# A change to a kernel

A Trainium2 kernel in Tile for eight cores. Each change is traced through the code before it is run; then its result is given, and at the end why.

## The inputs

From the reference program:

~~~python
D_MODEL = 1024
BATCH = 1
SEQ = 1024
DEPTH = 1
HEAD_DIM = 64
SWA_Q_HEADS = 8
SWA_KV_HEADS = 2
SWA_GROUP = SWA_Q_HEADS // SWA_KV_HEADS
WINDOW = 128
SWA_BLOCK = 128
DIFF_HEADS = 4
DIFF_QBLOCK = 128
ROPE_THETA = 10000.0
N_EXPERTS = 32
TOP_K = 4
D_FF = D_MODEL
SWIGLU_LIMIT = 7.0
SWIGLU_ALPHA = 1.702
MOE_BLOCK = 128
RMS_EPS = 1e-5
SWA_Q_W = SWA_Q_HEADS * HEAD_DIM
SWA_KV_W = SWA_KV_HEADS * HEAD_DIM
DIFF_QK_W = DIFF_HEADS * 2 * HEAD_DIM
DIFF_V_W = DIFF_HEADS * 2 * HEAD_DIM
IN_SPLITS = (SWA_Q_W, SWA_KV_W, SWA_KV_W, DIFF_QK_W, DIFF_QK_W, DIFF_V_W, D_MODEL, D_MODEL)
IN_WIDTH = sum(IN_SPLITS)
kernel_name = "hybrid_swa_sink_diffattn_gated_moe"
_drawn_inputs = setup_float32
def setup_float32(seed: int = 0) -> dict:
    key = jax.random.key(0)
    ks = jax.random.split(key, 22)
    n = lambda k, shape, s: jax.random.normal(k, shape, jnp.float32) * s
    L, D, E, F = DEPTH, D_MODEL, N_EXPERTS, D_FF
    return {
        "x": n(ks[0], (BATCH, SEQ, D), 1.0),
        "attn_norm_g": 1.0 + n(ks[1], (L, D), 0.01),
        "w_in": n(ks[2], (L, D, IN_WIDTH), D ** -0.5),
        "b_in": n(ks[3], (L, IN_WIDTH), 0.02),
        "swa_sinks": n(ks[4], (L, SWA_Q_HEADS), 0.5),
        "diff_lambda_q1": n(ks[5], (L, HEAD_DIM), 0.1),
        "diff_lambda_k1": n(ks[6], (L, HEAD_DIM), 0.1),
        "diff_lambda_q2": n(ks[7], (L, HEAD_DIM), 0.1),
        "diff_lambda_k2": n(ks[8], (L, HEAD_DIM), 0.1),
        "diff_subln_g": 1.0 + n(ks[9], (L, 2 * HEAD_DIM), 0.01),
        "w_swa_out": n(ks[10], (L, SWA_Q_W, D), SWA_Q_W ** -0.5),
        "w_diff_out": n(ks[11], (L, DIFF_V_W, D), DIFF_V_W ** -0.5),
        "w_o": n(ks[12], (L, D, D), D ** -0.5),
        "ffn_norm_g": 1.0 + n(ks[13], (L, D), 0.01),
        "router_w": n(ks[14], (L, D, E), D ** -0.5),
        "router_b": n(ks[15], (L, E), 0.01),
        "w1": n(ks[16], (L, E, D, 2 * F), D ** -0.5),
        "b1": n(ks[17], (L, E, 2 * F), 0.01),
        "w2": n(ks[18], (L, E, F, D), F ** -0.5),
        "b2": n(ks[19], (L, E, D), 0.01),
        "final_norm_g": 1.0 + n(ks[20], (D,), 0.01),
    }
def setup_float32(seed=0):
    import zlib
    import numpy as np
    out = dict(_drawn_inputs(seed))
    spreads = {}
    factors = {'swa_sinks': 7.391,
     'diff_lambda_q1': 29.08,
     'diff_subln_g': 7.894,
     'b1': 8.0,
     'b2': 46.537,
     'final_norm_g': 200.0,
     'ffn_norm_g': 2.922,
     'router_b': 8.872}
    for name, (base, spread) in spreads.items():
        noise = np.random.default_rng([zlib.crc32(name.encode()), seed]).standard_normal(out[name].shape)
        drawn = base * np.exp(spread * noise) if base else spread * noise
        out[name] = __import__('jax').numpy.asarray(drawn.astype(out[name].dtype))
    for name, factor in factors.items():
        out[name] = (out[name] * factor).astype(out[name].dtype)
    return out
def setup_inputs():
    return {k: jnp.asarray(v).astype(jnp.bfloat16) for k, v in setup_float32(0).items()}
~~~

## The kernel

This version passes the check below.

~~~python
import math
import ml_dtypes
import numpy as np
import concourse.bass as bass
from concourse import mybir
F32 = mybir.dt.float32
BF16 = mybir.dt.bfloat16
FP16 = mybir.dt.float16
U32 = mybir.dt.uint32
I32 = mybir.dt.int32
ACT = mybir.ActivationFunctionType
ALU = mybir.AluOpType
AX = mybir.AxisListType
SEQ = 1024
D = 1024
NT = 8
EPS = 1e-5
NE = 8
NEG = -1.0e30
GROUPS = [list(range(8))]
def input_shard_spec():
    ax = ("core_a", "core_b", "hbm")
    return {
        "w1": (None, ax[:2], None, None),
        "b1": (None, ax[:2], None),
        "w2": (None, ax[:2], ax[2], None),
    }
def _tables():
    pos = np.arange(SEQ, dtype=np.float32)
    inv = 10000.0 ** (-np.arange(0, 64, 2, dtype=np.float32) / 64)
    ang = pos[:, None] * inv[None, :].astype(np.float32)
    c, s = np.cos(ang).T, np.sin(ang).T
    c64 = np.concatenate([c, c], 0)
    s64 = np.concatenate([-s, s], 0)
    tab = np.stack([np.concatenate([c64, c64], 0), np.concatenate([s64, s64], 0)], 1)
    return tab.astype(np.float16)
def _bf_consts():
    i = np.arange(128)
    ident = np.eye(128)
    perm = np.zeros((128, 128))
    for m in range(128):
        g, r = divmod(m, 64)
        perm[g * 64 + (r + 32) % 64, m] = 1.0
    mprev = np.where(i[None, :] > i[:, None], 0.0, NEG)
    mcur = np.where(i[None, :] <= i[:, None], 0.0, NEG)
    tri = (i[:, None] < i[None, :]).astype(np.float64)
    ones = np.ones((128, 128))
    iota = np.broadcast_to(np.arange(128)[None, :], (128, 128))
    return np.concatenate([ident, perm, mprev, mcur, tri, ones, iota], 1).astype(ml_dtypes.bfloat16)
def _f_consts():
    p = np.arange(128)[:, None]
    thr = np.broadcast_to(np.array([128.0 * j for j in range(NT)] + [1e9])[None, :], (128, NT + 1))
    tokid = np.arange(NT)[None, :] * 128 + p
    return np.concatenate([thr, tokid, p, SEQ + p, -(SEQ + p)], 1).astype(np.float32)
def kernel(tc, ins, outs):
    nc = tc.nc
    out = outs[0]
    pid = nc.partition_id()
    x_d = ins["x"][0]
    w_in = ins["w_in"][0]
    b_in = ins["b_in"]
    tab_d = nc.inline_tensor(_tables(), name="rope_tab")
    cst_d = nc.inline_tensor(_bf_consts(), name="bf_consts")
    tok_d = nc.inline_tensor(_f_consts(), name="f_consts")
    hdram = nc.dram_tensor("h_all", [SEQ, D], BF16)
    hmine = nc.dram_tensor("h_mine", [128, D], BF16)
    ydram = nc.dram_tensor("y_part", [SEQ + 128, D], BF16)
    from contextlib import ExitStack
    with ExitStack() as stk:
        cp = stk.enter_context(tc.sbuf_pool(name="consts", bufs=1))
        wp = stk.enter_context(tc.sbuf_pool(name="wexp", bufs=1))
        ps = stk.enter_context(tc.psum_pool(name="ps", bufs=2))
        def psA():
            return ps.tile([128, 1024], F32, name="psA", tag="A")
        def psB():
            return ps.tile([128, 1024], BF16, name="psB", tag="B")
        def psC(shape):
            return ps.tile(shape, F32, name="psC", tag="C")
        cst = cp.tile([128, 7 * 128], BF16, name="cst")
        nc.scalar.dma_start(out=cst[:], in_=cst_d[:, :])
        ident = cst[:, 0:128]
        perm = cst[:, 128:256]
        mpc = cst[:, 256:512]
        mcur = cst[:, 384:512]
        tri = cst[:, 512:640]
        ones = cst[:, 640:768]
        iota = cst[:, 768:896]
        fc = cp.tile([128, 2 * NT + 4], F32, name="fc")
        nc.scalar.dma_start(out=fc[:], in_=tok_d[:, :])
        thr = fc[:, 0 : NT + 1]
        tokid = fc[:, NT + 1 : 2 * NT + 1]
        prow = fc[:, 2 * NT + 1 : 2 * NT + 2]
        dum = fc[:, 2 * NT + 2 : 2 * NT + 3]
        ndum = fc[:, 2 * NT + 3 : 2 * NT + 4]
        mhalf = cp.tile([128, 8], F32, name="mhalf")
        nc.vector.memset(mhalf[:], -0.5)
        x2 = cp.tile([128, D], F32, name="x2")
        gall = cp.tile([128, NT, 32], F32, name="gall")
        def rstd_of(pool, ssq, n, width, name):
            v = pool.tile([128, width], F32, name=name + "v")
            nc.vector.tensor_scalar(v[:], ssq, 1.0 / n, EPS, op0=ALU.mult, op1=ALU.add)
            r = pool.tile([128, width], F32, name=name + "r")
            nc.gpsimd.tensor_tensor(r[:], v[:], mhalf[:, 0:width], op=ALU.pow)
            return r
        half = pid % 2
        w1t, w2t = [None] * NE, [None] * NE
        def load_expert(pool, e):
            w1t[e] = pool.tile([128, 8, 1024], BF16, name=f"w1_{e}", tag=f"w1_{e % 6}")
            w2t[e] = pool.tile([128, 4, 1024], BF16, name=f"w2_{e}", tag=f"w2_{e % 6}")
            for i in range(2):
                nc.sync.dma_start(
                    out=w1t[e][:, :, i * 512 : (i + 1) * 512],
                    in_=ins["w1"][0, e][:, bass.ds(i * 1024 + half * 512, 512)].rearrange("(k p) c -> p k c", p=128),
                )
            nc.sync.dma_start(out=w2t[e][:], in_=ins["w2"][0, e].rearrange("(k p) c -> p k c", p=128))
        b1f = cp.tile([128, 8, NE], F32, name="b1f")
        with ExitStack() as fstk:
            fp = fstk.enter_context(tc.sbuf_pool(name="front", bufs=1))
            astk = fstk.enter_context(ExitStack())
            ap = astk.enter_context(tc.sbuf_pool(name="attn", bufs=1))
            wk = astk.enter_context(tc.sbuf_pool(name="work", bufs=2))
            gat = ap.tile([128, D], BF16, name="gat")
            nc.scalar.dma_start(out=gat[:], in_=ins["attn_norm_g"][0].partition_broadcast(128))
            wq = ap.tile([128, 8, 128], BF16, name="wq")
            wkk = ap.tile([128, 8, 128], BF16, name="wkk")
            wv = ap.tile([128, 8, 192], BF16, name="wv")
            def wcols(off, n):
                return w_in[:, bass.ds(off, n)].rearrange("(k p) c -> p k c", p=128)
            xs = []
            for t in range(NT):
                xt = wk.tile([128, D], BF16, name="xt", tag="xt", bufs=4)
                nc.sync.dma_start(out=xt[:], in_=x_d[t * 128 : (t + 1) * 128, :])
                xs.append(xt)
            nc.sync.dma_start(out=wq[:, :, 0:64], in_=wcols(768 + pid * 64, 64))
            nc.sync.dma_start(out=wq[:, :, 64:128], in_=wcols(pid * 64, 64))
            nc.sync.dma_start(out=wkk[:, :, 0:64], in_=wcols(1280 + pid * 64, 64))
            nc.sync.dma_start(out=wkk[:, :, 64:128], in_=wcols(512 + (pid // 4) * 64, 64))
            nc.sync.dma_start(out=wv[:, :, 0:128], in_=wcols(1792 + (pid // 2) * 128, 128))
            nc.sync.dma_start(out=wv[:, :, 128:192], in_=wcols(640 + (pid // 4) * 64, 64))
            bqk = fp.tile([128, 2], BF16, name="bqk")
            bcol = b_in.rearrange("a b -> b a")
            with nc.allow_non_contiguous_dma(reason="tiny bias columns"):
                nc.scalar.dma_start(out=bqk[0:64, 0:1], in_=bcol[bass.ds(768 + pid * 64, 64), :])
                nc.scalar.dma_start(out=bqk[64:128, 0:1], in_=bcol[bass.ds(pid * 64, 64), :])
                nc.scalar.dma_start(out=bqk[0:64, 1:2], in_=bcol[bass.ds(1280 + pid * 64, 64), :])
                nc.scalar.dma_start(out=bqk[64:128, 1:2], in_=bcol[bass.ds(512 + (pid // 4) * 64, 64), :])
            bqf = fp.tile([128, 2], F32, name="bqf")
            nc.vector.tensor_scalar(bqf[:, 0:1], bqk[:, 0:1], 0.125, None, op0=ALU.mult)
            nc.vector.tensor_copy(bqf[:, 1:2], bqk[:, 1:2])
            bv = fp.tile([128, 192], BF16, name="bv")
            nc.scalar.dma_start(out=bv[:, 0:128], in_=b_in[0, bass.ds(1792 + (pid // 2) * 128, 128)].partition_broadcast(128))
            nc.scalar.dma_start(out=bv[:, 128:192], in_=b_in[0, bass.ds(640 + (pid // 4) * 64, 64)].partition_broadcast(128))
            tab = ap.tile([128, 2, SEQ], FP16, name="tab")
            nc.scalar.dma_start(out=tab[:], in_=tab_d[:, :, :])
            sink = fp.tile([128, 1], BF16, name="sink")
            nc.scalar.dma_start(out=sink[:], in_=ins["swa_sinks"][0, bass.ds(pid, 1)].partition_broadcast(128))
            sinkf = fp.tile([128, 1], F32, name="sinkf")
            nc.vector.tensor_copy(sinkf[:], sink[:])
            lamv = fp.tile([128, 4, 64], BF16, name="lamv")
            for i, k in enumerate(("diff_lambda_q1", "diff_lambda_q2", "diff_lambda_k1", "diff_lambda_k2")):
                nc.scalar.dma_start(out=lamv[:, i, :], in_=ins[k][0].partition_broadcast(128))
            xl = fp.tile([128, D], BF16, name="xl")
            nc.scalar.dma_start(out=xl[:], in_=x_d[bass.ds(pid * 128, 128), :])
            wg = []
            for i in range(2):
                w = fp.tile([128, 8, D], BF16, name=f"wg{i}", tag="W16", bufs=2)
                nc.sync.dma_start(out=w[:], in_=w_in[:, 2304 + i * D : 2304 + (i + 1) * D].rearrange("(k p) c -> p k c", p=128))
                wg.append(w)
            bg = fp.tile([128, 2048], BF16, name="bg")
            nc.scalar.dma_start(out=bg[:], in_=b_in[0, 2304:4352].partition_broadcast(128))
            gsub = fp.tile([128, 128], BF16, name="gsub")
            nc.scalar.dma_start(out=gsub[:], in_=ins["diff_subln_g"][0].partition_broadcast(128))
            gff = fp.tile([128, D], BF16, name="gff")
            nc.scalar.dma_start(out=gff[:], in_=ins["ffn_norm_g"][0].partition_broadcast(128))
            rwb = fp.tile([128, 8, 32], BF16, name="rwb")
            nc.scalar.dma_start(out=rwb[:], in_=ins["router_w"][0].rearrange("(k p) c -> p k c", p=128))
            rb = fp.tile([128, 32], BF16, name="rb")
            nc.scalar.dma_start(out=rb[:], in_=ins["router_b"][0].partition_broadcast(128))
            b1r = fp.tile([NE, 1024], BF16, name="b1r")
            for i in range(2):
                nc.scalar.dma_start(out=b1r[:, i * 512 : (i + 1) * 512], in_=ins["b1"][0][:, bass.ds(i * 1024 + half * 512, 512)])
            tpb = psB()
            for j in range(8):
                nc.tensor.transpose(tpb[:, j * NE : (j + 1) * NE], b1r[:, j * 128 : (j + 1) * 128], ident[0:NE, 0:NE])
            nc.vector.tensor_copy(b1f[:].rearrange("p j e -> p (j e)"), tpb[:, 0 : 8 * NE])
            nc.vector.tensor_scalar(b1f[:, 4:8, :], b1f[:, 4:8, :], 1.0, None, op0=ALU.add)
            zt = fp.tile([128, D], BF16, name="zt")
            nc.gpsimd.memset(zt[:], 0.0)
            for t in range(9):
                nc.gpsimd.dma_start(out=ydram[t * 128 : (t + 1) * 128, :], in_=zt[:])
            for e in range(3):
                load_expert(wp, e)
            lp = fp.tile([128, 2, 64], F32, name="lp")
            nc.vector.tensor_tensor(lp[:], lamv[:, 0:2, :], lamv[:, 2:4, :], op=ALU.mult)
            ls = fp.tile([128, 2], F32, name="ls")
            nc.vector.tensor_reduce(ls[:], lp[:], axis=AX.X, op=ALU.add)
            le = fp.tile([128, 2], F32, name="le")
            nc.scalar.activation(le[:], ls[:], ACT.Exp)
            lam_init = 0.8 - 0.6 * math.exp(0.0)
            nlam = fp.tile([128, 1], F32, name="nlam")
            nc.vector.tensor_tensor(nlam[:], le[:, 1:2], le[:, 0:1], op=ALU.subtract)
            nc.vector.tensor_scalar(nlam[:], nlam[:], -lam_init, None, op0=ALU.add)
            hT = ap.tile([128, 8, SEQ], BF16, name="hT")
            for t in range(NT):
                sq = wk.tile([128, D], BF16, name="sq", tag="sq", bufs=1)
                ss = wk.tile([128, 1], F32, name="ss", tag="ss")
                nc.scalar.activation(sq[:], xs[t][:], ACT.Square, accum_out=ss[:])
                r = rstd_of(wk, ss[:], D, 1, "n1")
                xn = wk.tile([128, D], BF16, name="xn", tag="xn")
                nc.vector.scalar_tensor_tensor(xn[:], xs[t][:], r[:, 0:1], gat[:], op0=ALU.mult, op1=ALU.mult)
                tp = psB()
                for k in range(8):
                    nc.tensor.transpose(tp[:, k * 128 : (k + 1) * 128], xn[:, k * 128 : (k + 1) * 128], ident)
                nc.any.tensor_copy(hT[:, :, t * 128 : (t + 1) * 128], tp[:].rearrange("p (k c) -> p k c", k=8))
            V = ap.tile([128, NT, 192], BF16, name="V")
            for t in range(NT):
                pv = psC([128, 192])
                for k in range(8):
                    nc.tensor.matmul(pv[:], lhsT=hT[:, k, t * 128 : (t + 1) * 128], rhs=wv[:, k, :], start=(k == 0), stop=(k == 7))
                nc.vector.tensor_tensor(V[:, t, :], pv[:], bv[:], op=ALU.add)
            qk = []
            for i, w in enumerate((wq, wkk)):
                pa = psA()
                for h in range(2):
                    for k in range(8):
                        nc.tensor.matmul(pa[:, h * 512 : (h + 1) * 512], lhsT=w[:, k, :], rhs=hT[:, k, h * 512 : (h + 1) * 512], start=(k == 0), stop=(k == 7))
                q0 = ap.tile([128, SEQ], BF16, name=f"q0_{i}", tag="q0")
                nc.scalar.activation(q0[:], pa[:], ACT.Identity, bias=bqf[:, i : i + 1], scale=(0.125 if i == 0 else 1.0))
                pr = psA()
                for h in range(2):
                    nc.tensor.matmul(pr[:, h * 512 : (h + 1) * 512], lhsT=perm, rhs=q0[:, h * 512 : (h + 1) * 512], start=True, stop=True)
                qr = ap.tile([128, SEQ], BF16, name=f"qr_{i}")
                for h in range(2):
                    hs = slice(h * 512, (h + 1) * 512)
                    ta = wk.tile([128, 512], F32, name="ta", tag="ta", bufs=1)
                    nc.vector.tensor_tensor(ta[:], q0[:, hs], tab[:, 0, hs], op=ALU.mult)
                    tb = wk.tile([128, 512], F32, name="tb", tag="tb", bufs=1)
                    nc.vector.tensor_tensor(tb[:], pr[:, hs], tab[:, 1, hs], op=ALU.mult)
                    nc.vector.tensor_tensor(qr[:, hs], ta[:], tb[:], op=ALU.add)
                qk.append(qr)
            qT, kT = qk
            hl = fp.tile([128, 8, 128], BF16, name="hl")
            nc.vector.tensor_copy(hl[:], hT[:, :, bass.ds(pid * 128, 128)])
            sg = fp.tile([128, 2048], BF16, name="sg")
            for i in range(2):
                pg = psA()
                for h in range(2):
                    for k in range(8):
                        nc.tensor.matmul(pg[:, h * 512 : (h + 1) * 512], lhsT=hl[:, k, :], rhs=wg[i][:, k, h * 512 : (h + 1) * 512], start=(k == 0), stop=(k == 7))
                for h in range(2):
                    gt = wk.tile([128, 512], F32, name="gt", tag="ta", bufs=1)
                    o = i * 1024 + h * 512
                    nc.vector.tensor_tensor(gt[:], pg[:, h * 512 : (h + 1) * 512], bg[:, o : o + 512], op=ALU.add)
                    nc.scalar.activation(sg[:, o : o + 512], gt[:], ACT.Sigmoid)
            wo = fp.tile([128, 8, D], BF16, name="wo", tag="W16", bufs=2)
            nc.sync.dma_start(out=wo[:], in_=ins["w_o"][0].rearrange("(k p) c -> p k c", p=128))
            wsd = fp.tile([128, 8, D], BF16, name="wsd", tag="W16", bufs=2)
            nc.sync.dma_start(out=wsd[:, 0:4, :], in_=ins["w_swa_out"][0].rearrange("(k p) c -> p k c", p=128))
            nc.sync.dma_start(out=wsd[:, 4:8, :], in_=ins["w_diff_out"][0].rearrange("(k p) c -> p k c", p=128))
            snd = fp.tile([128, NT, 192], BF16, name="snd")
            rcv = fp.tile([128, NT, 192], BF16, name="rcv")
            for n in range(NT):
                kn = (n + 1) * 128
                S = psA()
                for c0 in range(0, kn, 512):
                    c1 = min(kn, c0 + 512)
                    last = c1 == kn
                    nc.tensor.matmul(S[:, c0:c1], lhsT=qT[0:64, n * 128 : (n + 1) * 128], rhs=kT[0:64, c0:c1], start=True, stop=not last)
                    if last:
                        nc.tensor.matmul(S[:, kn - 128 : kn], lhsT=ident, rhs=mcur, start=False, stop=True)
                nm = wk.tile([128, 1], F32, name="nm", tag="nm")
                nc.vector.tensor_reduce(nm[:], S[:, 0:kn], axis=AX.X, op=ALU.max, negate=True)
                P = wk.tile([128, SEQ], BF16, name="P", tag="P")
                rs = wk.tile([128, 1], F32, name="rs", tag="rs")
                nc.scalar.activation(P[:, 0:kn], S[:, 0:kn], ACT.Exp, bias=nm[:, 0:1], accum_out=rs[:])
                ri = wk.tile([128, 1], F32, name="ri", tag="ri")
                nc.vector.reciprocal(ri[:], rs[:])
                tp = psB()
                for j in range(n + 1):
                    nc.tensor.transpose(tp[:, j * 128 : (j + 1) * 128], P[:, j * 128 : (j + 1) * 128], ident)
                PT = wk.tile([128, SEQ], BF16, name="PT", tag="PT")
                nc.any.tensor_copy(PT[:, 0:kn], tp[:, 0:kn])
                po = psC([128, 128])
                for j in range(n + 1):
                    nc.tensor.matmul(po[:], lhsT=PT[:, j * 128 : (j + 1) * 128], rhs=V[:, j, 0:128], start=(j == 0), stop=(j == n))
                nc.vector.tensor_scalar(snd[:, n, 0:128], po[:], ri[:, 0:1], None, op0=ALU.mult)
                k0 = 128 if n == 0 else 0
                S2 = psC([128, 256])
                nc.tensor.matmul(S2[:, k0:256], lhsT=qT[64:128, n * 128 : (n + 1) * 128], rhs=kT[64:128, n * 128 - 128 + k0 : n * 128 + 128], start=True, stop=False)
                nc.tensor.matmul(S2[:, k0:256], lhsT=ident, rhs=mpc[:, k0:256], start=False, stop=True)
                m2 = wk.tile([128, 1], F32, name="m2", tag="m2")
                nc.vector.tensor_reduce(m2[:], S2[:, k0:256], axis=AX.X, op=ALU.max)
                nm2 = wk.tile([128, 1], F32, name="nm2", tag="nm2")
                nc.vector.tensor_scalar(nm2[:], m2[:], sinkf[:, 0:1], -1.0, op0=ALU.max, op1=ALU.mult)
                P2 = wk.tile([128, 256], BF16, name="P2", tag="P2")
                rs2 = wk.tile([128, 1], F32, name="rs2", tag="rs2")
                nc.scalar.activation(P2[:, k0:256], S2[:, k0:256], ACT.Exp, bias=nm2[:, 0:1], accum_out=rs2[:])
                es = wk.tile([128, 1], F32, name="es", tag="es")
                nc.scalar.activation(es[:], sinkf[:], ACT.Exp, bias=nm2[:, 0:1])
                ri2 = wk.tile([128, 1], F32, name="ri2", tag="ri2")
                nc.vector.tensor_tensor(ri2[:], rs2[:], es[:], op=ALU.add)
                nc.vector.reciprocal(ri2[:], ri2[:])
                tp2 = psB()
                for j in range(k0 // 128, 2):
                    nc.tensor.transpose(tp2[:, j * 128 : (j + 1) * 128], P2[:, j * 128 : (j + 1) * 128], ident)
                PT2 = wk.tile([128, 256], BF16, name="PT2", tag="PT2")
                nc.any.tensor_copy(PT2[:, k0:256], tp2[:, k0:256])
                po2 = psC([128, 64])
                for j in range(k0 // 128, 2):
                    nc.tensor.matmul(po2[:], lhsT=PT2[:, j * 128 : (j + 1) * 128], rhs=V[:, n - 1 + j, 128:192], start=(j == k0 // 128), stop=(j == 1))
                nc.vector.tensor_scalar(snd[:, n, 128:192], po2[:], ri2[:, 0:1], None, op0=ALU.mult)
            with tc.collective(replica_groups=GROUPS, shared_outs=[rcv[:]], sems=1) as cc:
                (rs_,) = cc.sems
                inc = cc.remote_dma_broadcast_einops(rcv[:], snd[:], remote_sem=rs_, rearrange="R P S F -> S P R F")
                cc.wait_inc(rs_, inc, acquire=[rcv[:]])
            astk.close()
            mp = fstk.enter_context(tc.sbuf_pool(name="mixp", bufs=1))
            rd = rcv[:].rearrange("p (h c) f -> p h c f", c=2)
            ob = mp.tile([128, 4, 128], F32, name="ob")
            nc.vector.scalar_tensor_tensor(ob[:], rd[:, :, 1, 0:128], nlam[:, 0:1], rd[:, :, 0, 0:128], op0=ALU.mult, op1=ALU.add)
            obq = mp.tile([128, 4, 128], F32, name="obq")
            nc.vector.tensor_tensor(obq[:], ob[:], ob[:], op=ALU.mult)
            oss = mp.tile([128, 4], F32, name="oss")
            nc.vector.tensor_reduce(oss[:], obq[:], axis=AX.X, op=ALU.add)
            orr = rstd_of(mp, oss[:], 128, 4, "on")
            obn = mp.tile([128, 4, 128], BF16, name="obn")
            gs8 = mp.tile([128, 128], F32, name="gs8")
            nc.vector.tensor_scalar(gs8[:], gsub[:], 1.0 - lam_init, None, op0=ALU.mult)
            for h in range(4):
                nc.vector.scalar_tensor_tensor(obn[:, h, :], ob[:, h, :], orr[:, h : h + 1], gs8[:], op0=ALU.mult, op1=ALU.mult)
            osw = mp.tile([128, 512], BF16, name="osw")
            nc.vector.tensor_copy(osw[:].rearrange("p (r f) -> p r f", r=8), rcv[:, :, 128:192])
            tp = psB()
            for j in range(4):
                nc.tensor.transpose(tp[:, j * 128 : (j + 1) * 128], osw[:, j * 128 : (j + 1) * 128], ident)
                nc.tensor.transpose(tp[:, 512 + j * 128 : 512 + (j + 1) * 128], obn[:, j, :], ident)
            oT = mp.tile([128, 1024], BF16, name="oT")
            nc.vector.tensor_copy(oT[:], tp[:])
            mix = mp.tile([128, 1024], F32, name="mix")
            pya = psA()
            for h in range(2):
                for k in range(4):
                    nc.tensor.matmul(pya[:, h * 512 : (h + 1) * 512], lhsT=oT[:, k * 128 : (k + 1) * 128], rhs=wsd[:, k, h * 512 : (h + 1) * 512], start=(k == 0), stop=(k == 3))
            nc.vector.tensor_tensor(mix[:], pya[:], sg[:, 0:1024], op=ALU.mult)
            pyb = psA()
            for h in range(2):
                for k in range(4):
                    nc.tensor.matmul(pyb[:, h * 512 : (h + 1) * 512], lhsT=oT[:, 512 + k * 128 : 512 + (k + 1) * 128], rhs=wsd[:, 4 + k, h * 512 : (h + 1) * 512], start=(k == 0), stop=(k == 3))
            mxb = mp.tile([128, 1024], F32, name="mxb")
            nc.vector.tensor_tensor(mxb[:], pyb[:], sg[:, 1024:2048], op=ALU.mult)
            mixb = mp.tile([128, 1024], BF16, name="mixb")
            nc.vector.tensor_tensor(mixb[:], mix[:], mxb[:], op=ALU.add)
            tp = psB()
            for k in range(8):
                nc.tensor.transpose(tp[:, k * 128 : (k + 1) * 128], mixb[:, k * 128 : (k + 1) * 128], ident)
            mT = mp.tile([128, 1024], BF16, name="mT")
            nc.vector.tensor_copy(mT[:], tp[:])
            po = psA()
            for h in range(2):
                for k in range(8):
                    nc.tensor.matmul(po[:, h * 512 : (h + 1) * 512], lhsT=mT[:, k * 128 : (k + 1) * 128], rhs=wo[:, k, h * 512 : (h + 1) * 512], start=(k == 0), stop=(k == 7))
            nc.vector.tensor_tensor(x2[:], po[:], xl[:], op=ALU.add)
            sq = mp.tile([128, D], BF16, name="sq", tag="sq")
            ss2 = mp.tile([128, 1], F32, name="ss2")
            nc.scalar.activation(sq[:], x2[:], ACT.Square, accum_out=ss2[:])
            r2 = rstd_of(mp, ss2[:], D, 1, "n2")
            h2f = mp.tile([128, D], F32, name="h2f")
            nc.vector.scalar_tensor_tensor(h2f[:], x2[:], r2[:, 0:1], gff[:], op0=ALU.mult, op1=ALU.mult)
            h2b = mp.tile([128, D], BF16, name="h2b")
            nc.vector.tensor_copy(h2b[:], h2f[:])
            nc.sync.dma_start(out=hmine[:, :], in_=h2b[:])
            identf = mp.tile([128, 128], F32, name="identf")
            nc.vector.tensor_copy(identf[:], ident)
            ptf = psA()
            for k in range(8):
                nc.tensor.transpose(ptf[:, k * 128 : (k + 1) * 128], h2f[:, k * 128 : (k + 1) * 128], identf[:])
            h2T = mp.tile([128, D], F32, name="h2T")
            nc.vector.tensor_copy(h2T[:], ptf[:])
            rwf = mp.tile([128, 8, 32], F32, name="rwf")
            nc.vector.tensor_copy(rwf[:], rwb[:])
            pl = psC([128, 32])
            for k in range(8):
                nc.tensor.matmul(pl[:], lhsT=h2T[:, k * 128 : (k + 1) * 128], rhs=rwf[:, k, :], start=(k == 0), stop=(k == 7))
            lg = mp.tile([128, 32], F32, name="lg")
            nc.vector.tensor_tensor(lg[:], pl[:], rb[:], op=ALU.add)
            t8 = mp.tile([128, 8], F32, name="t8")
            nc.vector.max(t8[:], lg[:])
            nmx = mp.tile([128, 1], F32, name="nmx")
            nc.vector.tensor_scalar(nmx[:], t8[:, 0:1], -1.0, None, op0=ALU.mult)
            ex = mp.tile([128, 32], F32, name="ex")
            nc.scalar.activation(ex[:], lg[:], ACT.Exp, bias=nmx[:, 0:1])
            em = mp.tile([128, 32], F32, name="em")
            es4 = mp.tile([128, 1], F32, name="es4")
            nc.vector.scalar_tensor_tensor(em[:], lg[:], t8[:, 3:4], ex[:], op0=ALU.is_ge, op1=ALU.mult, accum_out=es4[:])
            re4 = mp.tile([128, 1], F32, name="re4")
            nc.vector.reciprocal(re4[:], es4[:])
            G = mp.tile([128, 32], F32, name="G")
            nc.vector.tensor_scalar(G[:], em[:], re4[:, 0:1], None, op0=ALU.mult)
            with tc.collective(replica_groups=GROUPS, shared_outs=[gall[:], hdram[:, :]], sems=2) as cc:
                sa, sb = cc.sems
                ia = cc.remote_dma_broadcast_einops(gall[:], G[:], remote_sem=sa, repeat="R p f -> S p R f")
                ib = cc.remote_dma_broadcast_einops(hdram[:, :].flatten(), hmine[:, :].flatten(), remote_sem=sb, repeat="R c -> S (R c)")
                cc.wait_inc(sa, ia, acquire=[gall[:]])
                cc.wait_inc(sb, ib, acquire=[hdram[:, :]])
            b2s = mp.tile([32, D], BF16, name="b2s")
            nc.scalar.dma_start(out=b2s[:], in_=ins["b2"][0])
            Gb = mp.tile([128, 32], BF16, name="Gb")
            nc.vector.tensor_copy(Gb[:], G[:])
            tpg = psB()
            nc.tensor.transpose(tpg[0:32, 0:128], Gb[:], ident)
            GT = mp.tile([32, 128], BF16, name="GT")
            nc.vector.tensor_copy(GT[:], tpg[0:32, 0:128])
            pb = psA()
            for h in range(2):
                nc.tensor.matmul(pb[:, h * 512 : (h + 1) * 512], lhsT=GT[:], rhs=b2s[:, h * 512 : (h + 1) * 512], start=True, stop=True)
            nc.vector.tensor_tensor(x2[:], x2[:], pb[:], op=ALU.add)
        wp2 = stk.enter_context(tc.sbuf_pool(name="wexp2", bufs=1, reuse_waits="tile"))
        for e in range(3, 6):
            load_expert(wp2, e)
        dp = stk.enter_context(tc.sbuf_pool(name="disp", bufs=1))
        mstk = stk.enter_context(ExitStack())
        mk = mstk.enter_context(tc.sbuf_pool(name="moe", bufs=2))
        g4 = dp.tile([128, NT, NE], F32, name="g4")
        nc.vector.tensor_copy(g4[:], gall[:, :, bass.ds((pid // 2) * NE, NE)])
        mb = dp.tile([128, NT, NE], BF16, name="mb")
        nc.vector.tensor_scalar(mb[:], g4[:], 0.0, None, op0=ALU.is_gt)
        pp = psC([128, NT, NE])
        nc.tensor.matmul(pp[:], lhsT=tri, rhs=mb[:], start=True, stop=False)
        for kt in range(NT - 1):
            n = NT - 1 - kt
            nc.tensor.matmul(pp[:, kt + 1 :, :], lhsT=ones, rhs=mb[:, kt : kt + 1, :].to_broadcast([128, n, NE]), start=False, stop=(kt == NT - 2))
        pc = psC([128, NE])
        for kt in range(NT):
            nc.tensor.matmul(pc[:], lhsT=ones, rhs=mb[:, kt, :], start=(kt == 0), stop=(kt == NT - 1))
        cnt = dp.tile([128, NE], F32, name="cnt")
        nc.vector.tensor_copy(cnt[:], pc[:])
        jb = dp.tile([128, NE, NT], F32, name="jb")
        nc.vector.tensor_tensor(jb[:], cnt[:].unsqueeze(2).to_broadcast([128, NE, NT]), thr[:, 0:NT].unsqueeze(1).to_broadcast([128, NE, NT]), op=ALU.is_gt)
        nbf = dp.tile([128, NE], F32, name="nbf")
        nc.vector.tensor_reduce(nbf[:], jb[:], axis=AX.X, op=ALU.add)
        nbi = dp.tile([128, NE], I32, name="nbi")
        nc.vector.tensor_copy(nbi[:], nbf[:])
        nblk = [nc.values_load(nbi[0:1, e : e + 1], min_val=0, max_val=NT) for e in range(NE)]
        posm = dp.tile([128, NT, NE], F32, name="posm")
        nc.vector.scalar_tensor_tensor(posm[:], pp[:], 1.0, mb[:], op0=ALU.add, op1=ALU.mult)
        nc.vector.tensor_scalar(posm[:], posm[:], -1.0, None, op0=ALU.add)
        NK = NT * NE
        posf = posm[:].rearrange("p t e -> p (t e)")
        ge = dp.tile([128, NK, NT + 1], F32, name="ge")
        nc.vector.tensor_tensor(ge[:], posf.unsqueeze(2).to_broadcast([128, NK, NT + 1]), thr.unsqueeze(1).to_broadcast([128, NK, NT + 1]), op=ALU.is_ge)
        bsum = dp.tile([128, NK], F32, name="bsum")
        nc.vector.tensor_reduce(bsum[:], ge[:, :, 1:NT], axis=AX.X, op=ALU.add)
        rr = dp.tile([128, NK], F32, name="rr")
        nc.vector.scalar_tensor_tensor(rr[:], bsum[:], -128.0, posf, op0=ALU.mult, op1=ALU.add)
        boh = dp.tile([128, NK, NT], F32, name="boh")
        nc.vector.tensor_tensor(boh[:], ge[:, :, 0:NT], ge[:, :, 1 : NT + 1], op=ALU.subtract)
        bv2 = dp.tile([128, NK, NT, 2], FP16, name="bv2")
        nc.vector.tensor_tensor(bv2[:, :, :, 0].rearrange("p (t e) b -> p t (e b)", t=NT), boh[:].rearrange("p (t e) b -> p t (e b)", t=NT), tokid.unsqueeze(2).to_broadcast([128, NT, NE * NT]), op=ALU.mult)
        nc.vector.tensor_tensor(bv2[:, :, :, 1], boh[:], g4[:].rearrange("p t e -> p (t e)").unsqueeze(2).to_broadcast([128, NK, NT]), op=ALU.mult)
        idxg = dp.tile([128, NE, NT], U32, name="idxg")
        idxs = dp.tile([128, NE, NT], U32, name="idxs")
        gate = dp.tile([128, NE, NT], F32, name="gate")
        pi = psC([128, NE, NT, 2])
        val = dp.tile([128, NE, NT], F32, name="val")
        rb_ = dp.tile([128, NT], F32, name="rb_")
        nc.vector.tensor_scalar(rb_[:], thr[:, 0:NT], prow[:, 0:1], None, op0=ALU.add)
        nc.vector.tensor_tensor(val[:], cnt[:].unsqueeze(2).to_broadcast([128, NE, NT]), rb_[:].unsqueeze(1).to_broadcast([128, NE, NT]), op=ALU.is_gt)
        nc.vector.tensor_scalar(val[:], val[:], ndum[:, 0:1], dum[:, 0:1], op0=ALU.mult, op1=ALU.add)
        def index(es):
            for e in es:
                roh = mk.tile([128, NT, 128], BF16, name="roh", tag="roh")
                for kt in range(NT):
                    c = kt * NE + e
                    nc.vector.tensor_scalar(roh[:, kt, :], iota, rr[:, c : c + 1], None, op0=ALU.is_equal)
                for kt in range(NT):
                    nc.tensor.matmul(pi[:, e, :, :], lhsT=roh[:, kt, :], rhs=bv2[:, kt * NE + e, :, :], start=(kt == 0), stop=(kt == NT - 1))
            sl = slice(es[0], es[-1] + 1)
            nc.vector.tensor_copy(idxg[:, sl, :], pi[:, sl, :, 0])
            nc.vector.tensor_tensor(idxs[:, sl, :], pi[:, sl, :, 0], val[:, sl, :], op=ALU.add)
            nc.vector.tensor_copy(gate[:, sl, :], pi[:, sl, :, 1])
        def gather(ix, tag="xg"):
            xgt = mk.tile([128, D], BF16, name="xgt", tag=tag, bufs=2)
            nc.gpsimd.indirect_dma_start(
                out=xgt[:], out_offset=None, in_=hdram[:, :],
                in_offset=bass.IndirectOffsetOnAxis(ap=ix, axis=0),
            )
            return xgt
        def block(e, xgt, gcol, icol):
            xT = mk.tile([128, 8, 128], BF16, name="xT", tag="xT")
            tp = psB()
            for k in range(8):
                nc.tensor.transpose(tp[:, k * 128 : (k + 1) * 128], xgt[:, k * 128 : (k + 1) * 128], ident)
            nc.vector.tensor_copy(xT[:].rearrange("p k c -> p (k c)"), tp[:])
            aT = mk.tile([128, 4, 128], BF16, name="aT", tag="aT")
            for j in range(4):
                pg = psC([128, 2, 128])
                for i in range(2):
                    for k in range(8):
                        nc.tensor.matmul(pg[:, i, :], lhsT=w1t[e][:, k, i * 512 + j * 128 : i * 512 + (j + 1) * 128], rhs=xT[:, k, :], start=(k == 0), stop=(k == 7))
                gc = mk.tile([128, 128], F32, name="gc", tag="gc")
                nc.vector.tensor_scalar(gc[:], pg[:, 0, :], b1f[:, j, e : e + 1], 7.0, op0=ALU.add, op1=ALU.min)
                sgm = mk.tile([128, 128], F32, name="sgm", tag="sgm")
                nc.scalar.activation(sgm[:], gc[:], ACT.Sigmoid, scale=1.702)
                ud = mk.tile([128, 128], F32, name="ud", tag="ud")
                nc.vector.tensor_scalar(ud[:], pg[:, 1, :], b1f[:, 4 + j, e : e + 1], 8.0, op0=ALU.add, op1=ALU.min)
                tt = mk.tile([128, 128], F32, name="tt", tag="tt")
                nc.gpsimd.tensor_tensor(tt[:], gc[:], sgm[:], op=ALU.mult)
                nc.vector.scalar_tensor_tensor(aT[:, j, :], ud[:], -6.0, tt[:], op0=ALU.max, op1=ALU.mult)
            py = psA()
            for h in range(2):
                for k in range(4):
                    nc.tensor.matmul(py[:, h * 512 : (h + 1) * 512], lhsT=aT[:, k, :], rhs=w2t[e][:, k, h * 512 : (h + 1) * 512], start=(k == 0), stop=(k == 3))
            ys = mk.tile([128, D], BF16, name="ys", tag="ys")
            nc.scalar.mul(ys[:], py[:], gcol)
            nc.gpsimd.indirect_dma_start(
                out=ydram[:, :],
                out_offset=bass.IndirectOffsetOnAxis(ap=icol, axis=0),
                in_=ys[:],
                in_offset=None,
                compute_op=ALU.add,
            )
        index([0, 1])
        xg = {}
        for e in (0, 1):
            for b in (0, 1):
                xg[e, b] = gather(idxg[:, e, b : b + 1], f"xg{b}")
        index(list(range(2, NE)))
        for e in range(NE):
            block(e, xg[e, 0], gate[:, e, 0:1], idxs[:, e, 0:1])
            with tc.If(nblk[e] > 1):
                block(e, xg[e, 1], gate[:, e, 1:2], idxs[:, e, 1:2])
                with tc.If(nblk[e] > 2):
                    block(e, gather(idxg[:, e, 2:3], "xg2"), gate[:, e, 2:3], idxs[:, e, 2:3])
                    with tc.For_i(3, nblk[e], 1) as i:
                        cc_ = mk.tile([128, 1], F32, name="cc_", tag="cc_")
                        nc.vector.tensor_copy(cc_[:], gate[:, e, bass.ds(i, 1)])
                        ig = mk.tile([128, 1], U32, name="ig", tag="ig")
                        nc.vector.tensor_copy(ig[:], idxg[:, e, bass.ds(i, 1)])
                        ic = mk.tile([128, 1], U32, name="ic", tag="ic")
                        nc.vector.tensor_copy(ic[:], idxs[:, e, bass.ds(i, 1)])
                        block(e, gather(ig[:], "xg2"), cc_[:, 0:1], ic[:])
            if e < 2:
                load_expert(wp, 6 + e)
            if e + 2 < NE:
                for b in (0, 1):
                    xg[e + 2, b] = gather(idxg[:, e + 2, b : b + 1], f"xg{b}")
        mstk.close()
        ep = stk.enter_context(tc.sbuf_pool(name="fin", bufs=1))
        yr = ep.tile([128, D], BF16, name="yr")
        with tc.collective(replica_groups=GROUPS, shared_outs=[yr[:]], shared_ins=[ydram[0:SEQ, :]], sems=1) as cc:
            (rs_,) = cc.sems
            inc = cc.remote_dma_broadcast_einops(yr[:], ydram[0:SEQ, :], remote_sem=rs_, reduce="R (S p) f -> S p f", op=ALU.add)
            cc.wait_inc(rs_, inc, acquire=[yr[:]], acquire_for_writing=[ydram[0:SEQ, :]])
        nc.vector.tensor_tensor(x2[:], x2[:], yr[:], op=ALU.add)
        sq = ep.tile([128, D], BF16, name="sqf")
        ss3 = ep.tile([128, 1], F32, name="ss3")
        nc.scalar.activation(sq[:], x2[:], ACT.Square, accum_out=ss3[:])
        r3 = rstd_of(ep, ss3[:], D, 1, "n3")
        gfin = ep.tile([128, D], BF16, name="gfin")
        nc.scalar.dma_start(out=gfin[:], in_=ins["final_norm_g"][:].partition_broadcast(128))
        fo = ep.tile([128, D], BF16, name="fo")
        nc.vector.scalar_tensor_tensor(fo[:], x2[:], r3[:, 0:1], gfin[:], op0=ALU.mult, op1=ALU.mult)
        fall = ep.tile([128, NT, D], BF16, name="fall")
        with tc.collective(replica_groups=GROUPS, shared_outs=[fall[:]], sems=1) as cc:
            (rs_,) = cc.sems
            inc = cc.remote_dma_broadcast_einops(fall[:], fo[:], remote_sem=rs_, repeat="R p f -> S p R f")
            cc.wait_inc(rs_, inc, acquire=[fall[:]])
        nc.sync.dma_start(out=out[0].rearrange("(r p) f -> p r f", p=128), in_=fall[:])
~~~

## The check

Each version is built for the chip and then run in the instruction-level simulator with its race detector on. The run must end, and the outputs must be finite and agree with the reference within bounds. A version can fail by a data race, a semaphore race, a deadlock, NaN or inf, wrong values, a read of memory that it has not written, or a refusal by the build. The simulator fills memory that was never written with NaN and refuses most reads of bytes that still belong to an earlier tile. Tile gives a tile its slot at its first write; tiles of one tag take their slots in the order in which the code first writes them, while other ready work may be reordered; a deadlock over slots is found when the kernel is built. The race detector takes semaphore waits and drains, with what follows from them, as order. Queue order serves between TensorE's matmuls and transposes, except in the row-tile case below; on another engine it does not order a compute instruction's write after an earlier compute instruction's read, whatever the distance. It also counts as data races, when nothing orders them, two engines on one PSUM bank and 32-partition quadrant, reads included; two matmuls from different row tiles of one tiling mode into one bank and quadrant; and two Pool instructions in which different Q7 cores both read or both write the same 16 partitions, the cores being counted from each operand's start partition. A wait on an engine's compute instruction covers its earlier compute instructions. Most reads of SBUF or PSUM bytes last written under another tensor's name are refused, padding included.

## Change 1, to the kernel above

~~~diff
--- before.py
+++ after.py
@@ -485,15 +485,21 @@
                 in_offset=bass.IndirectOffsetOnAxis(ap=ix, axis=0),
             )
             return xgt
-        def block(e, xgt, gcol, icol):
-            xT = mk.tile([128, 8, 128], BF16, name="xT", tag="xT")
+        def up(xgt, tag):
+            xT = mk.tile([128, 8, 128], BF16, name="xT", tag=tag, bufs=1 if "xT2_" in tag else 2)
             tp = psB()
             for k in range(8):
                 nc.tensor.transpose(tp[:, k * 128 : (k + 1) * 128], xgt[:, k * 128 : (k + 1) * 128], ident)
-            nc.vector.tensor_copy(xT[:].rearrange("p k c -> p (k c)"), tp[:])
+            xf = xT[:].rearrange("p k c -> p (k c)")
+            nc.vector.tensor_copy(xf[:, 0:512], tp[:, 0:512])
+            nc.scalar.copy(xf[:, 512:1024], tp[:, 512:1024])
+            return xT
+        def first(e, xT):
             aT = mk.tile([128, 4, 128], BF16, name="aT", tag="aT")
             for j in range(4):
-                pg = psC([128, 2, 128])
+                if j % 2 == 0:
+                    pgg = psC([128, 2, 2, 128])
+                pg = pgg[:, j % 2, :, :]
                 for i in range(2):
                     for k in range(8):
                         nc.tensor.matmul(pg[:, i, :], lhsT=w1t[e][:, k, i * 512 + j * 128 : i * 512 + (j + 1) * 128], rhs=xT[:, k, :], start=(k == 0), stop=(k == 7))
@@ -504,14 +510,17 @@
                 ud = mk.tile([128, 128], F32, name="ud", tag="ud")
                 nc.vector.tensor_scalar(ud[:], pg[:, 1, :], b1f[:, 4 + j, e : e + 1], 8.0, op0=ALU.add, op1=ALU.min)
                 tt = mk.tile([128, 128], F32, name="tt", tag="tt")
-                nc.gpsimd.tensor_tensor(tt[:], gc[:], sgm[:], op=ALU.mult)
-                nc.vector.scalar_tensor_tensor(aT[:, j, :], ud[:], -6.0, tt[:], op0=ALU.max, op1=ALU.mult)
+                nc.vector.scalar_tensor_tensor(tt[:], ud[:], -6.0, gc[:], op0=ALU.max, op1=ALU.mult)
+                nc.gpsimd.tensor_tensor(aT[:, j, :], tt[:], sgm[:], op=ALU.mult)
+            return aT
+        def second(e, aT, gcol, icol):
             py = psA()
-            for h in range(2):
-                for k in range(4):
+            for k in range(4):
+                for h in range(2):
                     nc.tensor.matmul(py[:, h * 512 : (h + 1) * 512], lhsT=aT[:, k, :], rhs=w2t[e][:, k, h * 512 : (h + 1) * 512], start=(k == 0), stop=(k == 3))
             ys = mk.tile([128, D], BF16, name="ys", tag="ys")
-            nc.scalar.mul(ys[:], py[:], gcol)
+            nc.scalar.mul(ys[:, 0:512], py[:, 0:512], gcol)
+            nc.vector.tensor_scalar(ys[:, 512:1024], py[:, 512:1024], gcol, None, op0=ALU.mult)
             nc.gpsimd.indirect_dma_start(
                 out=ydram[:, :],
                 out_offset=bass.IndirectOffsetOnAxis(ap=icol, axis=0),
@@ -519,31 +528,49 @@
                 in_offset=None,
                 compute_op=ALU.add,
             )
-        index([0, 1])
-        xg = {}
-        for e in (0, 1):
-            for b in (0, 1):
-                xg[e, b] = gather(idxg[:, e, b : b + 1], f"xg{b}")
-        index(list(range(2, NE)))
-        for e in range(NE):
-            block(e, xg[e, 0], gate[:, e, 0:1], idxs[:, e, 0:1])
-            with tc.If(nblk[e] > 1):
-                block(e, xg[e, 1], gate[:, e, 1:2], idxs[:, e, 1:2])
-                with tc.If(nblk[e] > 2):
-                    block(e, gather(idxg[:, e, 2:3], "xg2"), gate[:, e, 2:3], idxs[:, e, 2:3])
-                    with tc.For_i(3, nblk[e], 1) as i:
+        def col(tab, e, b):
+            return tab[:, e, b : b + 1]
+        NS = 5
+        def more(e, b, xT):
+            xg_n = gather(col(idxg, e, b + 1), "xg2") if b + 1 < NS else None
+            aT = first(e, xT)
+            xT_n = up(xg_n, f"xT2_{b}") if b + 1 < NS else None
+            second(e, aT, col(gate, e, b), col(idxs, e, b))
+            with tc.If(nblk[e] > b + 1):
+                if b + 1 < NS:
+                    more(e, b + 1, xT_n)
+                else:
+                    with tc.For_i(NS, nblk[e], 1) as i:
                         cc_ = mk.tile([128, 1], F32, name="cc_", tag="cc_")
                         nc.vector.tensor_copy(cc_[:], gate[:, e, bass.ds(i, 1)])
                         ig = mk.tile([128, 1], U32, name="ig", tag="ig")
                         nc.vector.tensor_copy(ig[:], idxg[:, e, bass.ds(i, 1)])
                         ic = mk.tile([128, 1], U32, name="ic", tag="ic")
                         nc.vector.tensor_copy(ic[:], idxs[:, e, bass.ds(i, 1)])
-                        block(e, gather(ig[:], "xg2"), cc_[:, 0:1], ic[:])
+                        aT = first(e, up(gather(ig[:], "xg2"), "xT2"))
+                        second(e, aT, cc_[:, 0:1], ic[:])
+        index([0, 1])
+        xg = {}
+        def pre(e, b):
+            xg[e, b] = gather(col(idxg, e, b), f"xg{b}")
+        pre(0, 0)
+        pre(0, 1)
+        pre(1, 0)
+        index(list(range(2, NE)))
+        xT0 = up(xg[0, 0], "xT0")
+        for e in range(NE):
+            aT = first(e, xT0)
+            xT1 = up(xg[e, 1], "xT1")
+            if e + 1 < NE:
+                xT0 = up(xg[e + 1, 0], "xT0")
+                pre(e + 1, 1)
+            if e + 2 < NE:
+                pre(e + 2, 0)
+            second(e, aT, col(gate, e, 0), col(idxs, e, 0))
+            with tc.If(nblk[e] > 1):
+                more(e, 1, xT1)
             if e < 2:
                 load_expert(wp, 6 + e)
-            if e + 2 < NE:
-                for b in (0, 1):
-                    xg[e + 2, b] = gather(idxg[:, e + 2, b : b + 1], f"xg{b}")
         mstk.close()
         ep = stk.enter_context(tc.sbuf_pool(name="fin", bufs=1))
         yr = ep.tile([128, D], BF16, name="yr")
~~~

### Trace

1. The hunks, in order.
 - `block` is split. `up(xgt, tag)` transposes into a psB tile and evacuates it by two engines: DVE columns 0:512, ACT columns 512:1024. Its `xT` tile carries the given tag, with 1 buffer for `xT2_*` and 2 otherwise.
 - `first` puts two `j` steps into one psC tile `[128, 2, 2, 128]`, as `pgg[:, j % 2]`.
 - The clamp product, already on DVE, now writes `tt`, and Pool writes `aT[:, j, :]` in bf16.
 - `second` runs `k` outside `h`; `ys` is written half by ACT, half by DVE.
 - `more` recurses over blocks 1 to 4 under nested Ifs, with `For_i(NS, ...)` behind them. It prefetches through `xg2` and `xT2_b`.
 - The expert loop prefetches through `pre`, tags `xg0`/`xg1`, `xT0`/`xT1`.

2. PSUM space. `[128, 2, 2, 128]` F32 is 512 words, 2048 B, exactly one bank. Tag A takes 2 banks × 2, B 1 × 2, C 1 × 2: eight banks, unchanged. Each matmul output in `pgg` stays at 128 columns inside one bank.

3. Do the accumulation groups in `pgg` clear one another? PE runs (j=0,i=0) k=0..7, then (0,1), (1,0), (1,1), each group finished before the next `start`. By the Trainium skill's PSUM page, `first_mm` clears the bank's bits and not its data, so finished sums survive. For j=2 a new tile is taken. In `second`, h=0 and h=1 are open together, but `py[:, 0:512]` and `py[:, 512:1024]` are 2048 B each, so they are different banks and different zero regions. The groups stay intact.

4. Two engines on one bank. `psB` is 1024 bf16, 2048 B, one bank: the DVE copy of `tp[:, 0:512]` and the ACT copy of `tp[:, 512:1024]` read the same bank and all quadrants. Can they overlap? There is no data dependency between them, and a read-read pair counts as a collision. Both are accesses of the one tile `tp`, and Tile's bank tracker serializes any same-bank pair of two engines within a tensor, without excepting reads. That gives a semaphore between them. Likewise PE writing `pgg` j=1 while DVE reads j=0 of the same tile is serialized. `py` halves lie in different banks, so ACT and DVE may run together there.

5. SBUF space, as the growth is seven 2048 B slots (9 `xT` slots against 2).
 - consts: 1792 + 96 + 32 + 4096 + 1024 + 256 = 7296.
 - wexp and wexp2: 6 × (16384 + 8192) = 147456.
 - disp: g4 256, mb 128, cnt 32, jb 256, nbf 32, nbi 32, posm 256, ge 2304, bsum 256, rr 256, boh 2048, bv2 2048, idxg/idxs/gate/val 1024, rb_ 32: 8960.
 - moe: roh 4096, xg0..2 12288, xT tags 18432, aT 2048, gc/sgm/ud/tt 4096, ys 4096, three small tags 192: 45248.
 The sum is 208960, against about 208 KiB (224 − 16 KiB); about 3,900 B remain. The page's figure is approximate, so the front phase is a useful comparison: consts 7296, wexp 73728, front 59808, attn 38912, work 29376, together 209120. That phase is built in the passing version and is larger. The space holds.

6. Gather slots. `pre(0,0)` takes xg0 slot 0, `pre(0,1)` xg1 slot 0, `pre(1,0)` xg0 slot 1. At e=0, `up(xg[0,1])` and `up(xg[1,0])` are written, then `pre(1,1)` takes xg1 slot 1 and `pre(2,0)` takes xg0 slot 0, whose reader `up(xg[0,0])` is earlier in the code. At e=3: `up(xg[3,1])`, `up(xg[4,0])`, `pre(4,1)` over the slot of (2,1), read at e=2, and `pre(5,0)` over (3,0), read at e=2. At e=6: `up(xg[7,0])`, `pre(7,1)`; at e=7 `up(xg[7,1])` finds its key. Every entry is gathered before its use, and every slot's last reader precedes the next writer.

7. `xT` slots. `xT0` for e+1 is written after `first(e)` is traced and takes the other buffer; the one for e+2 waits for `first(e)`. `xT1` is read in `more(e, 1)` inside the If; the tile's release depends on all its accessors, so with two buffers e+2 waits for work already written earlier. `xT2_1` has one buffer: written in `more(e, 1)`, last read in `more(e, 2)`; the next writer is `more(e+1, 1)`, later. `xT2_2` and `xT2_3` follow the same pattern. `xT2` in the loop lacks the underscore, hence 2 buffers. `aT` is always consumed by `second` before a third is made. No slot cycle appears.

8. Which blocks run? Block 0 is unconditional; block 1 under nblk>1; `more(e, 2)` under >2; 3 under >3; 4 under >4. At b=4, `b + 1 < NS` is false, so `xT_n` is None and unused; under nblk>5 the loop takes i = 5 up to nblk−1 ≤ 7. With nblk=3, `more(e, 2)` prefetches block 3 without using it: `idxg` there is written by `index`, with a zero for empty rows, so row 0 of `hdram` is read, in bounds. No block is skipped or repeated, and `idxs` still sends empty rows to the dump region.

9. `index([0, 1])` and `index(2..7)` precede the first `up` and `first`, so `pi` keeps its psC slot until its copies are done, and `first` takes a slot later. `col` reads columns already written.

10. Arithmetic and legality. Previously `max(ud, -6) * (gc * sgm)`; now `(max(ud, -6) * gc) * sgm`, both in F32 with one rounding to bf16. The Pool operands `tt`, `sgm`, `aT` are all SBUF and start at partition 0, so each core keeps its own partitions; PSUM is not touched by Pool. `nc.vector.tensor_scalar` takes `gcol` as an F32 `[128, 1]` pointer, one PSUM input and an SBUF output. ACT copy from bf16 PSUM is a legal read. The two halves of `ys` cover all 1024 columns before the scatter reads them, with Tile waits on both writers.

11. Scatters into `ydram` stay accumulating DMAs on one tensor, with Tile tracking the write overlap; the new gathers only read `hdram`. `load_expert(wp, 6 + e)` still follows every reader of expert e, the If included.

12. Weighing. The riskiest new access is the DVE and ACT read pair on one psB bank in `up`; Tile's same-bank serialization within a tensor closes it. The margin of about 3,900 B is next, and the larger front phase supports it. The depth of nested Ifs is a small residue. The forecast is that the version passes.

Verdict before the run: it passes the check (chance of passing: 85 in 100).

### Result

The version passed the check.

## Why change 1 passed

A near version deadlocked:

~~~text
concourse.bass_interp.DeadlockException: Deadlock detected!
Tile xT_2031 (needed by I-1923, BassTileConditionalBlock from kernel.py::539) is waiting for a slot of tag 'xT2' of pool 'moe' (bufs=2); all of that tag's slots are held by xT_1761, xT_1896.
If the tiles on a line above must be live at the same time, raise bufs= for their tag or give some of them another tag.
Core 0, ins I-8566, BassTileRelease from test.py::544 deadlocked waiting for instruction I-1992, InstMatmult from kernel.py::505 to complete in instruction I-8566
Core 0, ins I-8566, BassTileRelease from test.py::544 deadlocked waiting for instruction I-2011, InstMatmult from kernel.py::505 to complete in instruction I-8566
[cut]
~~~

From that version to this one:

~~~diff
--- before.py
+++ after.py
@@ -487,5 +487,5 @@
             return xgt
         def up(xgt, tag):
-            xT = mk.tile([128, 8, 128], BF16, name="xT", tag=tag)
+            xT = mk.tile([128, 8, 128], BF16, name="xT", tag=tag, bufs=1 if "xT2_" in tag else 2)
             tp = psB()
             for k in range(8):
@@ -535,5 +535,5 @@
             xg_n = gather(col(idxg, e, b + 1), "xg2") if b + 1 < NS else None
             aT = first(e, xT)
-            xT_n = up(xg_n, "xT2") if b + 1 < NS else None
+            xT_n = up(xg_n, f"xT2_{b}") if b + 1 < NS else None
             second(e, aT, col(gate, e, b), col(idxs, e, b))
             with tc.If(nblk[e] > b + 1):
~~~

The weakest place is the recursion in `more`. `xT_n` is written before `with tc.If(nblk[e] > b + 1)` and last read by `first(e, xT)` inside that arm, so Tile holds its slot across the whole nested block. For one expert, b=1, 2 and 3 each write such a tile, and three need slots at once when b=3 writes its own.

In the near version all three used `up(xg_n, "xT2")` with two slots. Its message fits exactly: `xT_2031`, needed by the conditional block I-1923, waits for tag 'xT2', whose slots are held by `xT_1761` and `xT_1896` (the tiles of b=1 and b=2, the two already written when b=3 asks for its own). The conditional block's line 539 is `with tc.If(nblk[e] > b + 1)`. The printed BassTileRelease waits on InstMatmult from line 505, which by the hunk headers is the matmul in `first`. The deciding rule, from code and message, is that a tile written before an arm and read inside it keeps its slot while the arm is placed.

Now `f"xT2_{b}"` gives each depth its own tag, with one writer per expert, and the loop's "xT2" has only its own tiles. `bufs=1 if "xT2_" in tag else 2` keeps three added slots to 6144 B; two each would add another 6144 B against about 3,900 B left (not run).

The deadlock was found at build, so the near version was never simulated.

On a chip. No chip run of this version is shown, and a pass in the simulator leaves that open.

The trace in hindsight. The forecast was right. Step 7 decided it: "`xT2_1` has one buffer: written in `more(e, 1)`, last read in `more(e, 2)`; the next writer is `more(e+1, 1)`" is the per-depth argument, and it holds for `xT2_2` and `xT2_3`. It did not spell out that three such tiles need slots together, which the near version's message shows. Recounting gives nine `xT` slots, 45248 B for moe, 208960 B in total and 209120 B for the front phase, as stated. The pass settles the space doubt of step 5, the nested-If doubt of step 12, and, for the simulator only, the shared-bank reads of step 4.

To carry over. When a recursion under nested Ifs writes a tile before the arm that reads it, count the tiles of that tag live at the deepest level against its slots, and give each depth its own tag if they exceed them; then add up the space that the new tags take.
